# A change to a kernel

A Trainium2 kernel in raw Bass. Each change is traced through the code before it is run; then its result is given, and at the end why.

## The inputs

From the reference program:

~~~python
D_MODEL = 1024
BATCH = 1
SEQ = 256
DEPTH = 2
PLE_DIM = 256
N_MIXERS = 2
D_FF = 2816
FFN_HALF = 0.5
MLA_HEADS = 16
MLA_Q_RANK = 512
MLA_KV_RANK = 256
MLA_NOPE = 64
MLA_ROPE = 32
MLA_V = 64
ROPE_THETA = 10000.0
FOX_HEADS = 16
FOX_HEAD_DIM = 64
Q_BLOCK = 128
EPS = 1e-6
N_MLA_LAYERS = (DEPTH + N_MIXERS - 1) // N_MIXERS
N_FOX_LAYERS = DEPTH // N_MIXERS
DEPTH_2 = 1
BRANCH_W = D_MODEL // 2
POOL_WINDOWS = (2, 4, 8, 16)
N_POOL_GROUPS = len(POOL_WINDOWS)
POOL_GROUP_W = BRANCH_W // N_POOL_GROUPS
DILATED_GROUPS = ((128, 1), (512, 4), (2048, 16))
N_ATT_GROUPS = len(DILATED_GROUPS)
HEAD_DIM = 64
HEADS_PER_GROUP = BRANCH_W // HEAD_DIM
N_ATT_HEADS = N_ATT_GROUPS * HEADS_PER_GROUP
QKV_W = N_ATT_HEADS * HEAD_DIM
NUM_BUCKETS = 32
MAX_DISTANCE = 1024
IN_W = 2 * BRANCH_W + 3 * QKV_W + BRANCH_W + 2 * D_MODEL
RMS_EPS = 1e-6
NEG_INF = -1e30
_drawn_inputs = setup_inputs
def setup_inputs(seed=0):
    out = dict(first_inputs(seed))
    for name, value in second_inputs(seed + 1).items():
        if name != "x":
            out[name + "_2"] = value
    return out
def setup_inputs(seed=0):
    import zlib
    import numpy as np
    out = dict(_drawn_inputs(seed))
    spreads = {}
    factors = {'mla_g_q_lat': 3.292,
     'mla_g_qn': 3.404,
     'mla_g_kn': 3.43,
     'fox_g_qn': 3.068,
     'fox_g_kn': 2.706,
     'norm_gain_2': 3.971,
     'b_gate_2': 28.701,
     'rel_bias_2': 4.641,
     'pool_scale_2': 3.137}
    for name, (base, spread) in spreads.items():
        noise = np.random.default_rng([zlib.crc32(name.encode()), seed]).standard_normal(out[name].shape)
        drawn = base * np.exp(spread * noise) if base else spread * noise
        out[name] = __import__('jax').numpy.asarray(drawn.astype(out[name].dtype))
    for name, factor in factors.items():
        out[name] = (out[name] * factor).astype(out[name].dtype)
    return out
~~~

## The kernel

This version passes the check below. Parts that the changes do not touch are left out, as marked.

~~~python
from contextlib import ExitStack
import numpy as np
import concourse.bass as bass
from concourse import mybir
F32 = mybir.dt.float32
F32R = mybir.dt.float32r
BF16 = mybir.dt.bfloat16
I32 = mybir.dt.int32
ALU = mybir.AluOpType
ACT = mybir.ActivationFunctionType
AX = mybir.AxisListType.X
P = 128
S = 256
NT = S // P
D = 1024
DK = D // P
# ... lines 17 to 28 left out
RING = 4
GC = 2048
# ... lines 31 to 77 left out
    before = {"mla": (1, 1, 1, 0), "fox": (0, 0, 0, 1), "b2": (0, 0, 0, 0)}
# ... lines 79 to 89 left out
def build(nc, I, out):
    with ExitStack() as ctx:
        def sem(name):
            return ctx.enter_context(nc.semaphore(name))
# ... lines 94 to 101 left out
        wh = sb("wh", [P, RING, GC], F32R)
        wl = sb("wl", [P, RING, GC], F32R)
        h = sb("h", [P, NT, D])
        hn = sb("hn", [P, NT, D])
        x_at = top[0]
        xh = sb("xh", [P, DK, S], F32R)
        xl = sb("xl", [P, DK, S], F32R)
# ... lines 109 to 134 left out
            def x(name, shape, dt=F32, offset=None):
                n = int(np.prod(shape[1:])) * (2 if dt == BF16 else 4)
                o = at[0] if offset is None else offset
                at[0] = max(at[0], o + (n + 31) // 32 * 32)
                return nc.alloc_sbuf_tensor_at(name, list(shape), dt, offset=XB + o)
            return x
        x = region()
        ah = x("ah", [P, 2 * FCH, S], F32R)
        al = x("al", [P, 2 * FCH, S], F32R)
        sg = x("sg", [P, 2, NT, 256])
        a_n = x("a_n", [P, 2, NT, 256])
# ... lines 146 to 152 stand in the diff
        qn = x("qn", [P, NT, H * DQ])
        kn = x("kn", [P, NT, H * DQ])
        vn = x("vn", [P, NT, H * HD])
        lat = x("lat", [P, NT, QR + KVR])
        o_l = NT * (H * DQ * 2 + H * HD + QR + KVR) * 4
        lh = x("lh", [P, 6, S], F32R)
        ll = x("ll", [P, 6, S], F32R)
        qkT = x("qkT", [P, 2, 2 * S], offset=o_l)
# ... lines 161 to 184 left out
        zh = x("zh", [P, DK, S], F32R)
        zl = x("zl", [P, DK, S], F32R)
        gts = x("gts", [P, NT, 2 * D])
        o_g = (2 * 3 * NT * 512 + 2 * DK * S) * 4
# ... lines 189 to 204 left out
        mg = x("mg", [P, NT, D])
        fg = x("fg", [P, D])
# ... lines 207 to 215 left out
        acc_t = ctx.enter_context(nc.psum_tensor("acc", [P, NT, 2, 512], F32))
# ... lines 217 to 220 left out
        h_d = nc.dram_tensor("h_by_token", (S, D), F32, kind="Internal")
        def acc(q, t):
            return acc_t[:, t, q % 2, :]
# ... lines 224 to 230 left out
        raw_in = [sem(f"raw_in{i}") for i in range(RING)]
        piece_in = [sem(f"piece_in{i}") for i in range(DK)]
        piece_hi = sem("piece_hi")
        piece_lo = sem("piece_lo")
        warm_set = sem("warm_set")
        hi_done = sem("hi_done")
        lo_done = sem("lo_done")
        w_used = sem("w_used")
        acc_ready = sem("acc_ready")
# ... lines 240 to 245 stand in the diff
        xh_done = sem("xh_done")
        silu_done = sem("silu_done")
        ah_done = sem("ah_done")
        gate_done = sem("gate_done")
        lat_sq = sem("lat_sq")
        lat_rstd = sem("lat_rstd")
        lh_done = sem("lh_done")
        heads_sq = sem("heads_sq")
# ... lines 254 to 284 left out
        def acc_reads(q):
            return 2 * (q // 2) + 2
        def tile_ready(eng, q, t, g, i=0, di=0):
            if t == 0 or g is None:
                eng.wait_ge(acc_ready, q + 1 + di * i)
            else:
                eng.wait_ge(w_used, g + 1 + 2 * di * i)
# ... lines 292 to 310 left out
        def _(sp):
            def room(g, i=0):
                if g >= RING + 2:
                    sp.wait_ge(lo_done, g - RING - 1 + RING * i)
                elif g >= RING:
                    sp.wait_ge(piece_lo, 4 * (g - RING + 1))
            def fetch(g, parts, i=0):
                room(g, i)
                for dst, src in parts:
                    sp.dma_start(dst, src).then_inc(raw_in[g % RING], 16)
# ... lines 321 to 324 left out
            def wide(g, w, row, col=0):
                dst = raw[:, g % RING, :].rearrange("p (k n) -> p k n", k=2)
                src = w[row:row + 256, col:col + D].rearrange("(k p) n -> p k n", p=P)
                fetch(g, [(dst[:, j:j + 1, :], src[:, j:j + 1, :]) for j in range(2)])
            def gate_up(g, w, k, c, i=0):
                dst = raw[:, g % RING, :].rearrange("p (k u n) -> p k u n", k=4, u=2)
                fetch(g, [(dst[:, :, j, :], w[512 * k:512 * k + 512, bass.ds(c * 256 + j * FF, 256)]
                           .rearrange("(k p) n -> p k n", p=P)) for j in range(2)], i)
            def ffn(name, w_in, w_out):
# ... lines 334 to 350 left out
                for c in range(FCH):
                    wide(g0 + 2 * FCH + c, w_out, 256 * c)
            def load_x(t):
                sp.dma_start(h[:, t, :], I["x"][0, t * P:(t + 1) * P, :]).then_inc(x_in[t], 16)
            load_x(0)
            ffn("f0", I["ffn1_w_in"][0], I["ffn1_w_out"][0])
            g = PLAN["mla"][0]
            for k in range(2):
                tall(g + k, I["mla_w_in"][0], 512 * k, QR, LAT - QR)
            for k in range(2):
                tall(g + 2 + k, I["mla_w_in"][0], 512 * k, 0)
            for c in range(2):
                wide(g + 4 + c, I["mla_w_ukv"][0], 0, D * c)
            for c in range(4):
                tall(g + 6 + c, I["mla_w_uq"][0], 0, 4 * DQ * c, 4 * DQ)
            for k in range(4):
                wide(g + 10 + k, I["mla_w_o"][0], 256 * k)
# ... lines 368 to 376 stand in the diff
            for c in range(6):
                for k in range(2):
                    tall(g + 2 * c + k + (c > 0), I["fox_w_in"][0], 512 * k, 512 * c)
                if c == 0:
                    dst = raw[:, (g + 2) % RING, 0:DK * H].rearrange("p (k n) -> p k n", k=DK)
                    src = I["fox_w_in"][0][:, 3 * D:3 * D + H].rearrange("(k p) n -> p k n", p=P)
                    fetch(g + 2, [(dst[:, 4 * j:4 * j + 4, :], src[:, 4 * j:4 * j + 4, :]) for j in range(2)])
            for k in range(4):
                wide(g + 13 + k, I["fox_w_o"][0], 256 * k)
            ffn("f3", I["ffn2_w_in"][1], I["ffn2_w_out"][1])
            ple("p1", 1)
            g = PLAN["b2"][0]
            for c, (what, j) in enumerate(B2_CHUNKS):
                for k in range(2):
                    tall(g + 2 * c + k, I["w_in_2"][0], 512 * k, B2_COL[what] + 512 * j)
            for n, (w, ks) in enumerate([("w_proj_a_2", 2), ("w_proj_b_2", 2), ("w_out_2", 4)]):
                for k in range(ks):
                    wide(g + 32 + 2 * n + k, I[w][0], 256 * k)
# ... lines 395 to 400 left out
        def rows_ready(eng, r, t):
            if r == 0:
                eng.wait_ge(x_in[t], 16)
            elif r in (4, 8):
                eng.wait_ge(h_added, NT * (r // 4 - 1) + t + 1)
            else:
                q = {1: PLAN["f0"][1] + 12, 2: PLAN["mla"][1] + 11 + H, 3: PLAN["f1"][1] + 12,
                     5: PLAN["f2"][1] + 12, 6: PLAN["fox"][1] + 8 + H, 7: PLAN["f3"][1] + 12,
                     9: PLAN["b2"][1] + B2_OUT + 1}[r]
                eng.wait_ge(acc_read[q % 2], acc_reads(q) - 1 + t)
        def x_cols(x, r, k, t):
            if r == 8:
                x = zh if x is xh else zl
# ... lines 414 to 422 left out
        def _(pe):
# ... lines 424 to 427 left out
            def wait_group(g, i=0):
                pe.wait_ge(lo_done, g - 1 + RING * i)
            def open_acc(q, i=0):
                if q >= 2:
                    pe.wait_ge(acc_read[q % 2], acc_reads(q - 2) + 2 * i)
            def open_tile(q, t):
                if q >= 2:
                    pe.wait_ge(acc_read[q % 2], acc_reads(q - 2) - 1 + t)
# ... lines 436 to 438 left out
            def products(dst, hi, lo, rhs_h, rhs_l, first, last):
                pe.matmul(dst, hi, rhs_h, start=first, stop=False)
                pe.matmul(dst, hi, rhs_l, start=False, stop=False)
                return pe.matmul(dst, lo, rhs_h, start=False, stop=last)
            def tall_group(g, q, ah_, al_, k0, kts, n, first, last, x_wait=None):
                s = g % RING
                for k in range(kts):
                    if x_wait:
                        for t in range(NT):
                            x_wait(t, k0 + k)
                    for t in range(NT):
# ... lines 450 to 453 left out
                        if last and t == 0 and k == kts - 1:
                            mm.then_inc(acc_ready, 1)
                mm.then_inc(w_used, 1)
            def wide_tile(g, q, t, ah_, al_, k0, first, last, between=None, x_wait=None):
                s = g % RING
                for k in range(2):
                    if x_wait:
                        x_wait(t, k0 + k)
# ... lines 462 to 470 left out
                    for n in range(2):
                        r = slice(k * D + n * 512, k * D + (n + 1) * 512)
                        mm = pe.matmul(acc(q + n, t), xb, wh[:, s, r], start=False, stop=en)
                        if en and t == 0:
                            mm.then_inc(acc_ready, 1)
                if t == NT - 1:
                    mm.then_inc(w_used, 1)
            def wide_first(g, q, ah_, al_):
                s = g % RING
                for n in range(2):
                    for t in range(NT):
                        open_tile(q + n, t)
                        for k in range(2):
                            r = slice(k * D + n * 512, k * D + (n + 1) * 512)
                            cols = slice(t * P, (t + 1) * P)
                            mm = products(acc(q + n, t), ah_[:, k, cols], al_[:, k, cols], wh[:, s, r], wl[:, s, r],
                                          k == 0, False)
                mm.then_inc(w_used, 1)
            def wide_stage(g0, q, ah_, al_, kts, k_first=0, x_wait=None, between=None, tiled=False):
                if not tiled:
                    open_acc(q)
                    open_acc(q + 1)
                last = kts // 2 - 1
                for t in range(NT):
                    if tiled:
                        open_tile(q, t)
                        open_tile(q + 1, t)
                    for j in range(last + 1):
                        if t == 0:
                            wait_group(g0 + j)
                        wide_tile(g0 + j, q, t, ah_, al_, k_first + 2 * j, j == 0, j == last,
                                  between if t and j == last else None, x_wait)
            def turn(b, cols, src, rows=P, m=ident):
                return pe.transpose(M[0:rows, b, cols], src, m[:, :])
            def turn_rows(name, t, rows=h, opened=None):
                rd = opened or PLAN[name][3]
                for b in (2 * t, 2 * t + 1):
                    open_m(b, rd[b])
                for k in range(DK):
                    o = (k // 2) * P
                    mm = turn(2 * t + k % 2, slice(o, o + P), rows[:, t, k * P:(k + 1) * P])
                    if k >= DK - 2:
                        mm.then_inc(m_ready[2 * t + k % 2], 1)
            def turn_h(name, r):
                def work():
                    rows_ready(pe, r, 0)
                    turn_rows(name, 0)
                return work
            def x_wait(name):
                rd = PLAN[name][3]
                return lambda t, k: pe.wait_ge(m_read[2 * t + k % 2], rd[2 * t + k % 2] + k // 2 + 1)
            def first_fill(name, r, g, q, n=512):
                ready = x_wait(name)
                for t in range(NT):
                    open_tile(q, t)
                    for k in range(DK):
# ... lines 527 to 538 left out
                        if t == 0 and k == DK - 1:
                            mm.then_inc(acc_ready, 1)
                        if t == NT - 1 and k % 4 == 3:
                            mm.then_inc(w_used, 1)
            def ffn(name, nname, r, after, r_after, with_p=None):
# ... lines 544 to 552 left out
                def turn_products(c, i=0):
                    b, q = c % 2, q0 + c
                    pe.wait_ge(acc_read[q % 2], acc_reads(q) + 2 * i)
# ... lines 556 to 598 left out
            def heads(name, nh, dk, q_of, k_of, v_of, qkT_, pr, pT_, ready):
                base = HEADS[name][1]
                sq = PLAN[name][1] + S_FILL[name]
                def step(i):
# ... lines 603 to 611 left out
                    if 0 <= i - 1 < nh:
# ... lines 613 to 622 left out
                        pe.matmul(sc[:, P:3 * P], identb[:, :], causal[:, :],
                                  start=False, stop=True).then_inc(acc_ready, 1)
                    if 0 <= i - 2 < nh:
                        j = i - 2
                        pe.wait_ge(acc_read[(sq + j) % 2], acc_reads(sq + j))
# ... lines 628 to 656 left out
            def turn_latents(ks, fill):
                pe.wait_ge(acc_read[fill % 2], acc_reads(fill))
                for k in ks:
                    if k % 2 == 0:
                        open_m(k // 2, r[k // 2])
                    for t in range(NT):
                        o = (k % 2) * S + t * P
                        mm = turn(k // 2, slice(o, o + P), lat[:, t, k * P:(k + 1) * P])
# ... lines 665 to 667 left out
            for k in range(2):
                wait_group(g + 2 + k)
                tall_group(g + 2 + k, q + 1, xh, xl, 4 * k, 4, QR, k == 0, k == 1)
                if k == 0:
                    turn_latents(range(4, 6), q)
            for c in range(2):
                wide_stage(g + 4 + c, q + 2 + 2 * c, lh, ll, 2, 4,
# ... lines 675 to 685 left out
            def mla_ready(i):
                if i % 8 == 0:
# ... lines 688 to 690 left out
                    pe.wait_ge(acc_read[fill % 2], acc_reads(fill))
            step = heads("mla", H, DQ, lambda i, t: qn[:, t, i * DQ:(i + 1) * DQ],
                         lambda i, t: kn[:, t, i * DQ:(i + 1) * DQ],
                         lambda i, t: vn[:, t, i * HD:(i + 1) * HD], qkT, probs, pT, mla_ready)
            for i in range(H + 3):
                step(i)
            turn_o("mla")
            wide_stage(g + 10, q + 10 + H, xh, xl, DK, 0, o_wait("mla"), turn_h("n2", 2))
            ffn("f1", "n2", 2, "n3", 3, with_p=0)
# ... lines 700 to 710 stand in the diff
            first_fill("n5", 5, g, q)
            open_acc(q + 1)
            wait_group(g + 2)
            tall_group(g + 2, q + 1, xh, xl, 0, DK, H, True, True)
            for c in range(1, 6):
                open_acc(q + 1 + c)
                for k in range(2):
                    wait_group(g + 1 + 2 * c + k)
                    tall_group(g + 1 + 2 * c + k, q + 1 + c, xh, xl, 4 * k, 4, 512, k == 0, k == 1)
# ... lines 720 to 726 left out
            def fox_ready(i):
                if i == 0:
                    pe.wait_ge(m_read[3], r[3] + 1)
                for c in (0, 2, 4):
                    fill = q + fox_fill(c + i // 8)
                    if i % 8 == 0:
                        pe.wait_ge(acc_read[fill % 2], acc_reads(fill))
# ... lines 734 to 739 left out
            wide_stage(g + 13, q + 7 + H, xh, xl, DK, 0, o_wait("fox"), turn_h("n6", 6))
# ... lines 741 to 745 left out
            def even(i):
                if i < NU:
                    grp, n = UNITS[i]
                    for c in B2_QKV[grp][0:2]:
                        fill = q + B2_FILL[c]
                        pe.wait_ge(acc_read[fill % 2], acc_reads(fill))
# ... lines 752 to 767 left out
            def odd(i):
# ... lines 769 to 781 left out
                if i:
# ... lines 783 to 787 left out
                    pe.wait_ge(acc_read[fill % 2], acc_reads(fill))
# ... lines 789 to 807 left out
            def turn_fill(fill, rows):
# ... lines 809 to 813 left out
                mm.then_inc(acc_ready, 1)
            for c in range(len(B2_CHUNKS)):
                open_acc(q + B2_FILL[c])
                if c == 0:
                    rows_ready(pe, 8, 1)
                    turn_rows("n8", 1)
                    ready = x_wait("n8")
# ... lines 821 to 826 left out
                if c == 10:
# ... lines 828 to 835 left out
                    mm.then_inc(acc_ready, 1)
                if c == 11:
                    fill = q + B2_MIX
                    open_acc(fill)
                    pe.wait_ge(acc_read[(q + B2_POOL) % 2], acc_reads(q + B2_POOL))
# ... lines 841 to 844 left out
                    mm.then_inc(acc_ready, 1)
                if c == 12:
                    pe.wait_ge(acc_read[(q + B2_MIX) % 2], acc_reads(q + B2_MIX))
# ... lines 848 to 851 left out
            wide_stage(g + 32, q + B2_PA, yah, yal, 4, 0,
                       lambda t, k: pe.wait_ge(acc_read[(q + B2_YAT) % 2], acc_reads(q + B2_YAT)) if t + k == 0
# ... lines 854 to 857 left out
            wide_stage(g + 34, q + B2_PB, ybh, ybl, 4, 0,
                       lambda t, k: pe.wait_ge(acc_read[(q + B2_YBT) % 2], acc_reads(q + B2_YBT)) if t + k == 0
# ... lines 860 to 864 left out
            wide_stage(g + 36, q + B2_OUT, zh, zl, DK, 0, merged_wait, None, True)
        @block.scalar
        def _(act):
            act.dma_start(ident[:, :], I["c_mats"][0]).then_inc(ident_in, 16)
            act.dma_start(gains[:, :], I["gains"]).then_inc(gains_in, 16)
# ... lines 870 to 872 left out
            def piece(k):
                w = slice(512 * (k % 4), 512 * (k % 4) + 512)
                act.wait_ge(piece_in[k], 16)
                act.activation(wh[:, k // 4, w], raw[:, k // 4, w], ACT.Copy).then_inc(piece_hi, 1)
            def split(g, i=0):
                s, n = g % RING, columns(g)
                act.wait_ge(raw_in[s], raw_at(g) + 32 * i)
                if g >= RING:
                    act.wait_ge(w_used, g - RING + 1 + RING * i)
# ... lines 882 to 891 left out
            def split_to(n):
                for g in range(done[0], min(n, NGROUPS)):
                    split(g)
                done[0] = max(done[0], min(n, NGROUPS))
# ... lines 896 to 899 left out
            def norm(name, r, before=None, gate=False):
                f, rd = PLAN[name][2:]
                for t in range(NT):
                    for k in range(DK):
                        b = 2 * t + k % 2
                        if r + t == 0 and k != 1:
                            piece(max(k - 1, 0))
                        if k < 2:
                            act.wait_ge(m_ready[b], f[b] + 1)
                        else:
                            act.wait_ge(m_read[b], rd[b] + k // 2)
                        c = NORM_GAIN[r] + k
                        act.activation(x_cols(xh, r, k, t), turned(r, k, t), ACT.Copy,
                                       scale=gains[:, c:c + 1]).then_inc(xh_done, 1)
                    if before and t + 1 < NT:
                        before(t + 1)
                    if not gate:
                        squares(r, t)
                        if t + 1 < NT and r:
                            split_to(done[0] + 1)
            def scaled(r, t):
                act.wait_ge(rstd_done, NT * r + t + 1)
                return rstd[:, t:t + 1]
            def ffn(name, r):
                g0, q0, f0, _ = PLAN[name]
                def silus(c, i=0):
                    q, g = q0 + c, g0 + 2 * c + 1
                    for t in range(NT):
# ... lines 928 to 930 left out
                        act.activation(sg[:, c % 2, t, :], acc(q, t)[:, 0:256], ACT.Silu,
                                       scale=rstd[:, t:t + 1]).then_inc(silu_done, 1)
                def round_a(c, i=0):
                    b = c % 2
                    act.wait_ge(m_ready[b], f0[b] + c // 2 + 1 + i)
                    act.activation(ah[:, bass.ds(i * 4 + 2 * c, 2), :],
                                   M[:, b, :].rearrange("p (k n) -> p k n", k=2), ACT.Copy).then_inc(ah_done, 1)
# ... lines 938 to 976 left out
            def round_latents(ks):
                for k in ks:
                    act.wait_ge(m_ready[k // 2], f[k // 2] + 1)
                    c = G_QLAT + k
                    act.activation(lh[:, k, :], M[:, k // 2, (k % 2) * S:(k % 2 + 1) * S], ACT.Copy,
                                   scale=gains[:, c:c + 1]).then_inc(lh_done, 1)
# ... lines 983 to 991 left out
            for c in range(2):
                for n in range(2):
                    fill = q + 2 + 2 * c + n
                    tile_ready(act, fill, 0, g + 4 + c)
                    if c == 0:
                        act.wait_ge(acc_read[fill % 2], acc_reads(fill - 2))
# ... lines 998 to 1005 left out
                for t in range(NT):
                    for n in range(2):
                        fill = q + 2 + 2 * c + n
                        act.wait_ge(acc_read[fill % 2], acc_reads(fill))
                    act.activation(sqb[:, t, 512 * c:512 * c + 512].rearrange("p (h d) -> p h d", d=NOPE),
                                   kn4[:, t, 8 * c:8 * c + 8, 0:NOPE], ACT.Square).then_inc(heads_sq, 1)
            def square_queries(c):
                w = slice(768 * c, 768 * c + 768)
                for t in range(NT):
                    for fill in (PLAN["mla"][1] + 6 + 2 * c, PLAN["mla"][1] + 7 + 2 * c):
                        act.wait_ge(acc_read[fill % 2], acc_reads(fill))
                    act.wait_ge(heads_ss, 2 * NT)
                    act.activation(sqb[:, t, w], qn[:, t, w], ACT.Square).then_inc(heads_sq, 1)
            for c in range(4):
# ... lines 1020 to 1022 left out
                act.activation(qn[:, 0, 384 * c:384 * c + 384], acc(fill, 0)[:, 0:384], ACT.Copy,
                               scale=lrs[:, 0, 0:1]).then_inc(acc_read[fill % 2], 1)
# ... lines 1025 to 1027 left out
            def heads(name, nh, dk, col):
# ... lines 1029 to 1031 left out
                def step(i):
                    if i < nh:
                        tb, tn = i % 2, i // 2
                        act.wait_ge(m_ready[tb], f[tb] + tn + 1)
                        if i >= 2:
                            act.wait_ge(acc_ready, sq + i - 1)
                        act.activation(qkT[0:dk, i % 2, 0:S], M[0:dk, tb, 0:S], ACT.Copy,
                                       scale=headg[0:dk, col:col + 1]).then_inc(m_read[tb], 1)
                    j = i - 1
                    if 0 <= j < nh:
# ... lines 1042 to 1044 left out
                        for t, (a, b) in enumerate(((0, P), (P, 3 * P))):
                            act.activation(probs[:, j % 2, a:b], acc(sq + j, 0)[:, a:b], ACT.Exp,
                                           bias=nmx[:, t, j:j + 1],
                                           scale=hrs[:, t, j:j + 1] if name == "mla" else 1.0,
                                           accum_out=rs[:, t, j:j + 1]).then_inc(acc_read[(sq + j) % 2], 1)
                return step
            def round_rows(fills):
                for b in range(4):
                    act.wait_ge(m_ready[b], fills[b] + 1)
                    t = b // 2
                    act.activation(xh[:, b % 2::2, t * P:(t + 1) * P], M[:, b, :].rearrange("p (k n) -> p k n", k=4),
                                   ACT.Copy).then_inc(oh_done, 1)
# ... lines 1057 to 1060 left out
                    square_queries(1)
                if 1 <= i < 7:
                    split_half((i + 1) % 2)
            round_rows(OT_FILLS["mla"])
            split_to(g + 16)
            norm("n2", 2)
            ffn("f1", 2)
            def ple(name, nname, r, after, r_after):
# ... lines 1069 to 1094 stand in the diff
            g, q, f, r = PLAN["fox"]
            split_to(g + 4)
            for c in range(6):
                e = g + 1 if c == 0 else g + 2 + 2 * c
                fill = q + fox_fill(c)
                if c:
                    split_to(e + 3)
                for t in range(NT):
                    if c == 0 and t:
                        split_to(g + 5)
                    tile_ready(act, fill, t, e)
                    if c < 4:
                        if c >= 2:
                            act.wait_ge(heads_ss, 8 + 2 * (c - 2) + t + 1)
                        act.activation(sqb[:, t, 512 * (c % 2):512 * (c % 2) + 512], acc(fill, t), ACT.Square,
                                       scale=scaled(5, t)).then_inc(heads_sq, 1)
                    else:
                        act.activation(vn[:, t, 512 * (c - 4):512 * (c - 3)], acc(fill, t), ACT.Copy,
                                       scale=rstd[:, t:t + 1]).then_inc(acc_read[fill % 2], 1)
                    if c == 0:
                        if t == 0:
                            act.wait_ge(acc_read[q % 2], acc_reads(q - 2))
                        act.activation(qn[:, t, 0:8 * DF].rearrange("p (h d) -> p h d", d=DF)[:, :, 0:HD],
                                       acc(q, t).rearrange("p (h d) -> p h d", d=HD), ACT.Copy)\
                           .then_inc(acc_read[q % 2], 1)
                if c == 0:
                    act.wait_ge(acc_read[(q + 1) % 2], acc_reads(q + 1))
                    act.activation(fl[:, 1, :, :], fl[:, 0, :, :], ACT.Abs).then_inc(forget_exp, 1)
                    act.wait_ge(forget_exp, 1)
                    act.activation(fl[:, 1, :, :], fl[:, 1, :, :], ACT.Exp, scale=-1.0).then_inc(forget_exp, 1)
# ... lines 1125 to 1133 left out
            norm("n6", 6)
# ... lines 1135 to 1138 left out
            def even(i):
                if i < NU:
                    n = 256 if UNITS[i][0] == 0 else 512
                    act.wait_ge(m_ready[0], hf[0] + 2 * i + 1)
                    act.activation(qT2[:, 0:n], M[:, 0, 0:n], ACT.Copy, scale=HD ** -0.5).then_inc(m_read[0], 1)
                if i:
                    act.wait_ge(m_ready[3], hf[3] + i)
                    act.activation(pT2[:, 1, :], M[:, 3, :], ACT.Copy).then_inc(m_read[3], 1)
            def odd(i):
                if i < NU:
                    grp, n = UNITS[i]
                    for lane in range(2):
                        act.wait_ge(max_done, 2 * H + 2 * i + lane + 1)
                        for m in range(2 if grp == 0 else 4):
                            if grp == 0:
                                t, head, cols = m, 2 * n + lane, slice(m * S, m * S + S)
                            else:
                                t, head, cols = m % 2, 4 * n + 2 * (m // 2) + lane, slice(m * P, m * P + P)
# ... lines 1157 to 1167 left out
            for c, (what, j) in enumerate(B2_CHUNKS):
                fill = q + B2_FILL[c]
                for k in range(2):
# ... lines 1171 to 1178 left out
                    if k == 1:
                        for t in range(NT):
                            if what in ("q", "v"):
                                tile_ready(act, fill, t, g + w)
                                act.activation(qkv[:, j % 2, 0 if what == "q" else 2, t, :], acc(fill, t),
                                               ACT.Copy, scale=scaledp(t)).then_inc(acc_read[fill % 2], 1)
                            elif what in ("a_gate", "b_gp"):
                                tile_ready(act, fill, t, g + w)
                                act.activation((s_a if what == "a_gate" else s_b)[:, t, :], acc(fill, t),
                                               ACT.Silu, scale=scaledp(t)).then_inc(acc_read[fill % 2], 1)
                            elif what == "g":
                                act.wait_ge(acc_read[fill % 2], acc_reads(fill) - 1 + t)
                                part = gts[:, t, 512 * j:512 * j + 512]
                                act.activation(part, part, ACT.Sigmoid).then_inc(gate_done, 1)
# ... lines 1193 to 1201 left out
                if c == 12:
                    pf = q + B2_YAT
                    for k in range(4):
                        act.wait_ge(acc_ready, pf + 1)
                        act.activation(yah[:, k, :], acc(pf, k // 2)[:, (k % 2) * S:(k % 2 + 1) * S], ACT.Copy,
                                       scale=gains[:, G_POOL + k:G_POOL + k + 1]).then_inc(oh_done, 1)
                if c == 14:
                    pf = q + B2_YBT
                    for b in range(2):
                        act.wait_ge(acc_ready, pf + 1)
                        act.activation(ybh[:, 2 * b:2 * b + 2, :], acc(pf, b).rearrange("p (k n) -> p k n", k=2),
                                       ACT.Copy).then_inc(oh_done, 1)
            split_to(g + 39)
            for b in range(4):
# ... lines 1216 to 1219 left out
                act.activation(zh[:, b % 2::2, t * P:(t + 1) * P], M[:, b, :].rearrange("p (k n) -> p k n", k=4),
                               ACT.Copy).then_inc(oh_done, 1)
# ... lines 1222 to 1224 left out
        def _(dve):
            done = [2]
            steps = [0]
            def link(ins):
                steps[0] += 1
                ins.then_inc(v_step, 1)
                dve.wait_ge(v_step, steps[0])
# ... lines 1232 to 1236 left out
            def split(g, i=0):
                s, n = g % RING, columns(g)
                dve.wait_ge(hi_done, g - 1 + RING * i)
# ... lines 1240 to 1249 left out
            def split_to(n):
                for g in range(done[0], min(n, NGROUPS)):
                    split(g)
                done[0] = max(done[0], min(n, NGROUPS))
            def rest(name, r, t):
                for k in range(DK):
# ... lines 1256 to 1258 left out
                    dve.wait_ge(xh_done, NT * DK * r + DK * t + k + 1)
                    c = NORM_GAIN[r] + k
                    dve.scalar_tensor_tensor(x_cols(xl, r, k, t), turned(r, k, t), gains[:, c:c + 1],
                                             x_cols(xh, r, k, t).bitcast(F32),
                                             ALU.mult, ALU.subtract).then_inc(m_read[b], 1)
            def scaled(r, t):
                dve.wait_ge(rstd_done, NT * r + t + 1)
                return rstd[:, t:t + 1]
# ... lines 1267 to 1379 left out
            for t in range(NT):
                dve.wait_ge(lat_sq, 2 * t + 2)
                dve.tensor_scalar(kpe[:, t, :], acc(q, t)[:, KVR:KVR + ROPE], scaled(1, t), None, ALU.mult)
                dve.tensor_scalar(lat[:, t, QR:QR + KVR], acc(q, t)[:, 0:KVR], rstd[:, t:t + 1], None,
                                  ALU.mult).then_inc(acc_read[q % 2], 1)
# ... lines 1385 to 1407 left out
            dve.wait_ge(acc_read[q % 2], acc_reads(q))
# ... lines 1409 to 1424 left out
            def scale_keys(c):
                for t in range(NT):
# ... lines 1427 to 1430 left out
                    dve.tensor_tensor(kv[:, :, NOPE:DQ], kpe[:, t, :].unsqueeze(1).to_broadcast([P, 8, ROPE]),
                                      by.to_broadcast([P, 8, ROPE]), ALU.mult).then_inc(heads_ready, 1)
# ... lines 1433 to 1444 left out
            for c in range(4):
# ... lines 1446 to 1448 left out
                dve.tensor_scalar(qn[:, 1, 384 * c:384 * c + 384], acc(fill, 1)[:, 0:384], lrs[:, 0, 1:2], None,
                                  ALU.mult).then_inc(acc_read[fill % 2], 1)
# ... lines 1451 to 1455 left out
            def heads(name, nh, dk, col):
                f, r = HEADS[name]
                sq = PLAN[name][1] + S_FILL[name]
                def step(i):
                    j = i - 1
                    if 0 <= j < nh:
                        dve.wait_ge(acc_ready, sq + j + 1)
                        sc = acc(sq + j, 0)
                        if name == "mla":
# ... lines 1465 to 1469 left out
                            dve.tensor_tensor(nmx[:, :, j], mx, hrs[:, 0:NT, j], ALU.mult).then_inc(max_done, 1)
# ... lines 1471 to 1474 left out
                    if i < nh:
                        tb, tn = i % 2, i // 2
                        dve.wait_ge(m_ready[tb], f[tb] + tn + 1)
                        if i >= 2:
                            dve.wait_ge(acc_ready, sq + i - 1)
                        dve.wait_ge(m_read[tb], r[tb] + 2 * tn + 1)
                        dve.tensor_scalar(qkT[0:dk, i % 2, S:2 * S], M[0:dk, tb, S:2 * S],
                                          headg[0:dk, col:col + 1], None, ALU.mult).then_inc(m_read[tb], 1)
                    j = i - 2
                    if 0 <= j < nh:
# ... lines 1485 to 1488 left out
                        dve.wait_ge(acc_read[(sq + j) % 2], acc_reads(sq + j))
                        dve.reciprocal(rin[:, :, j:j + 1], rs[:, :, j:j + 1]).then_inc(rin_done, 1)
                    j = i - 3
                    if 0 <= j < nh:
                        dve.wait_ge(m_ready[3], f[3] + j + 1)
                        dve.wait_ge(rin_done, (0 if name == "mla" else H) + j + 1)
                        dve.tensor_tensor(hn[:, :, j * HD:(j + 1) * HD],
                                          M[:, 3, 0:2 * HD].rearrange("p (t d) -> p t d", t=NT),
                                          rin[:, :, j:j + 1].to_broadcast([P, NT, HD]), ALU.mult)\
                           .then_inc(m_read[3], 1)
                return step
            def rest_rows(done):
                for b in range(4):
                    t = b // 2
                    dve.wait_ge(oh_done, done + b + 1)
                    dve.tensor_tensor(xl[:, b % 2::2, t * P:(t + 1) * P],
                                      M[:, b, :].rearrange("p (k n) -> p k n", k=4),
                                      xh[:, b % 2::2, t * P:(t + 1) * P].bitcast(F32), ALU.subtract)\
                       .then_inc(m_read[b], 1)
            def attention_out(name, step, g, q, o, r, nname):
# ... lines 1509 to 1518 left out
                rest(nname, r, 0)
                residual(q, g + o + 3, 1.0, 1)
                split_to(done[0] + 1)
                rest(nname, r, 1)
            attention_out("mla", heads("mla", H, DQ, 1), g, q + 10 + H, 10, 2, "n2")
            ffn("f1", 2, "n3")
            def ple(name, nname, r, after):
                g, q, _, _ = PLAN[name]
# ... lines 1527 to 1542 stand in the diff
                split_to(done[0] + 1)
            ple("p0", "n3", 3, "n4")
            ffn("f2", 4, "n5")
            g, q, f, r = PLAN["fox"]
            split_to(g + 4)
            def sum_heads(c):
                for t in range(NT):
                    dve.wait_ge(heads_sq, 8 + 2 * c + t + 1)
# ... lines 1551 to 1553 left out
            def scale_heads(c):
                dst, fill = (qf, kf)[c // 2], q + fox_fill(c)
                if c == 0:
                    dve.wait_ge(acc_read[fill % 2], acc_reads(fill))
                for t in range(NT):
                    dve.wait_ge(heads_rstd, 8 + 2 * c + t + 1)
                    o = dst[:, t, 8 * (c % 2):8 * (c % 2) + 8, 0:HD]
                    e = dve.tensor_tensor(o, o if c == 0 else heads3(acc(fill, t), HD),
                                          hrs[:, t, 8 * (c % 2):8 * (c % 2) + 8].unsqueeze(2).to_broadcast([P, 8, HD]),
                                          ALU.mult)
# ... lines 1564 to 1569 left out
            for t in range(NT):
                tile_ready(dve, q + 1, t, g + 2)
                dve.scalar_tensor_tensor(fl[:, 0, t, :], acc(q + 1, t)[:, 0:H], scaled(5, t), bf[:, :],
                                         ALU.mult, ALU.add).then_inc(acc_read[(q + 1) % 2], 1)
# ... lines 1574 to 1578 left out
            for c in range(1, 4):
# ... lines 1580 to 1584 left out
                if c == 1:
# ... lines 1586 to 1590 left out
                    dve.tensor_scalar(kf[:, :, :, HD + 1], dec, -1.0, None, ALU.mult).then_inc(m_read[3], 1)
# ... lines 1592 to 1665 left out
            for c, (what, j) in enumerate(B2_CHUNKS):
# ... lines 1667 to 1686 left out
                if c == 11:
                    pf = q + B2_MIX
                    for t in range(NT):
                        tile_ready(dve, pf, t, None)
                        dve.wait_ge(acc_read[(q + B2_FILL[10]) % 2], acc_reads(q + B2_FILL[10]))
# ... lines 1692 to 1720 left out
            for t in range(NT):
                for n in range(2):
                    fill = q + B2_PB + n
                    tile_ready(dve, fill, t, g + 35)
                    cols = slice(512 * n, 512 * n + 512)
# ... lines 1726 to 1745 left out
        def _(pool):
            steps = [0]
            def link(ins):
                steps[0] += 1
                ins.then_inc(p_step, 1)
                pool.wait_ge(p_step, steps[0])
# ... lines 1752 to 1754 left out
            def norm(r):
                for t in range(NT):
                    pool.wait_ge(sq_done, NT * r + t + 1)
                    inverse_rms(rstd[:, t:t + 1], ssq[:, t:t + 1], 1, D, rstd_done)
# ... lines 1759 to 1921 left out
def kernel(**inputs):
# ... lines 1923 to 1937 left out
    feed, I = {}, {}
    for name, a in arrays.items():
        feed[f"in_{name}_dram"] = a
        I[name] = nc.dram_tensor(f"in_{name}_dram", a.shape, mybir.dt.from_np(a.dtype), kind="ExternalInput").ap()
# ... lines 1942 to 1945 left out
~~~

## The check

Each version is built for the chip and then run in the instruction-level simulator with its race detector on. The run must end, and the outputs must be finite and agree with the reference within bounds. A version can fail by a data race, a semaphore race, a deadlock, NaN or inf, wrong values, a read of memory that it has not written, or a refusal by the build. The simulator fills memory that was never written with NaN and refuses most reads of bytes that still belong to an earlier tile.

## Change 1, to the kernel above

~~~diff
--- before.py
+++ after.py
@@ -146,7 +146,6 @@
         p_n = x("p_n", [P, NT, PLE])
         ph = x("ph", [P, 2, S], F32R)
         pl = x("pl", [P, 2, S], F32R)
-        pp = x("pp", [P, NT, D])
         x = region()
         gate = x("gate", [P, NT, D])
         x = region()
@@ -240,6 +239,7 @@
         acc_read = [sem(f"acc_read{i}") for i in range(2)]
         m_ready = [sem(f"m_ready{i}") for i in range(4)]
         m_read = [sem(f"m_read{i}") for i in range(4)]
+        proj_ready = sem("proj_ready")
         h_added = sem("h_added")
         sq_done = sem("sq_done")
         rstd_done = sem("rstd_done")
@@ -368,9 +368,9 @@
             ffn("f1", I["ffn2_w_in"][0], I["ffn2_w_out"][0])
             def ple(name, i):
                 g = PLAN[name][0]
-                wide(g, I["ple_w_proj"][i], 0)
                 for k in range(4):
-                    wide(g + 1 + k, I["ple_w_gate"][i], 256 * k)
+                    wide(g + k, I["ple_w_gate"][i], 256 * k)
+                wide(g + 4, I["ple_w_proj"][i], 0)
             ple("p0", 0)
             ffn("f2", I["ffn1_w_in"][1], I["ffn1_w_out"][1])
             g = PLAN["fox"][0]
@@ -700,11 +700,26 @@
             def ple(name, nname, r, after, r_after):
                 g, q, _, _ = PLAN[name]
                 fr = PLAN["f1" if name == "p0" else "f3"][3][2]
-                wide_stage(g, q, ph, pl, 2, 0, lambda t, k: pe.wait_ge(m_read[2], fr + 1) if t + k == 0 else None,
-                           None, True)
-                rows_ready(pe, r, 1)
-                turn_rows(nname, 1)
-                wide_stage(g + 1, q + 2, xh, xl, DK, 0, x_wait(nname), turn_h(after, r_after), True)
+                ready = x_wait(nname)
+                def gate_wait(t, k):
+                    if t == 0 and k == DK - 2:
+                        rows_ready(pe, r, 1)
+                        turn_rows(nname, 1)
+                    ready(t, k)
+                wide_stage(g, q, xh, xl, DK, 0, gate_wait, None, True)
+                wait_group(g + 4)
+                pe.wait_ge(m_read[2], fr + 1)
+                s = (g + 4) % RING
+                for t in range(NT):
+                    for n in range(2):
+                        open_tile(q + 2 + n, t)
+                        for k in range(2):
+                            if t + n + k == 3:
+                                turn_h(after, r_after)()
+                            w = slice(k * D + n * 512, k * D + (n + 1) * 512)
+                            mm = products(acc(q + 2 + n, t), ph[:, k, t * P:(t + 1) * P], pl[:, k, t * P:(t + 1) * P],
+                                          wh[:, s, w], wl[:, s, w], k == 0, k == 1)
+                        mm.then_inc(acc_ready if t == 0 else (proj_ready, w_used)[n], 1)
             ple("p0", "n3", 3, "n4", 4)
             ffn("f2", "n4", 4, "n5", 5)
             g, q, f, r = PLAN["fox"]
@@ -1069,26 +1084,16 @@
                 g, q, _, _ = PLAN[name]
                 def sigmoids(t):
                     for n in range(2):
-                        fill = q + 2 + n
-                        tile_ready(act, fill, t, g + 4)
-                        act.activation(gate[:, t, 512 * n:512 * n + 512], acc(fill, t), ACT.Sigmoid,
-                                       scale=scaled(r, t)).then_inc(acc_read[fill % 2], 1)
-                def project(t):
-                    for t in range(NT):
-                        split_to(g + 3 + t)
-                        for n in range(2):
-                            tile_ready(act, q + n, t, g)
-                            if t == 0:
-                                act.wait_ge(acc_read[(q + n) % 2], acc_reads(q + n - 2))
-                            act.activation(pp[:, t, 512 * n:512 * n + 512], acc(q + n, t), ACT.Copy)\
-                               .then_inc(acc_read[(q + n) % 2], 1)
-                norm(nname, r, project, True)
-                split_to(g + 5)
+                        tile_ready(act, q + n, t, g + 3)
+                        act.activation(gate[:, t, 512 * n:512 * n + 512], acc(q + n, t), ACT.Sigmoid,
+                                       scale=scaled(r, t)).then_inc(acc_read[(q + n) % 2], 1)
+                norm(nname, r, lambda t: split_to(g + 4), True)
                 for t in range(NT):
                     squares(r, t)
                 sigmoids(0)
                 split_to(g + 7)
-                norm(after, r_after, sigmoids)
+                sigmoids(1)
+                norm(after, r_after)
             ple("p0", "n3", 3, "n4", 4)
             ffn("f2", 4)
             norm("n5", 5)
@@ -1527,16 +1532,22 @@
                 def embed(t):
                     for n in range(2):
                         fill = q + 2 + n
+                        if t == 0:
+                            dve.wait_ge(acc_ready, fill + 1)
+                        elif n == 0:
+                            dve.wait_ge(proj_ready, 1 if name == "p0" else 2)
+                        else:
+                            dve.wait_ge(w_used, g + 5)
+                        dve.wait_ge(acc_read[(q + n) % 2], acc_reads(q + n) - 1 + t)
+                        cols = slice(512 * n, 512 * n + 512)
+                        dve.tensor_tensor(gate[:, t, cols], acc(fill, t), gate[:, t, cols], ALU.mult)\
+                           .then_inc(acc_read[fill % 2], 1)
                         dve.wait_ge(acc_read[fill % 2], acc_reads(fill) - 1 + t)
-                        dve.wait_ge(acc_read[(q + n) % 2], acc_reads(q + n))
-                        cols = slice(512 * n, 512 * n + 512)
-                        link(dve.tensor_tensor(gate[:, t, cols], gate[:, t, cols], pp[:, t, cols], ALU.mult))
                         e = dve.tensor_tensor(h[:, t, cols], h[:, t, cols], gate[:, t, cols], ALU.add)
                         if n:
                             e.then_inc(h_added, 1)
-                split_to(g + 5)
+                split_to(g + 7)
                 embed(0)
-                split_to(g + 7)
                 rest(after, r + 1, 0)
                 embed(1)
                 rest(after, r + 1, 1)
~~~

### Trace

1. The hunks in order.
   - SBUF: `pp` [P, NT, D] is removed; `ph`, `pl` and `gate` stay.
   - Semaphores: `proj_ready` is added.
   - SP: the four gate groups become g to g+3, and the projection group becomes g+4.
   - PE: the gate stage runs first into fills q, q+1, with `turn_rows(nname, 1)` moved inside it. The projection follows into q+2, q+3, using `acc_ready`, `proj_ready` and `w_used`.
   - ACT: `project` is removed. `sigmoids` reads q, q+1 and waits on group g+3; `sigmoids(1)` moves ahead of the next norm.
   - DVE: `embed` multiplies the PSUM projection by `gate`, increments `acc_read` itself, then adds into `h`. `split_to(g + 7)` moves up.

2. Group numbering. SP fetches gates at g..g+3 with rows 256*k, and the projection at g+4. PE uses `wide_stage(g, ..., DK, 0, ...)`, whose j = 0..3 uses g..g+3, then `wait_group(g + 4)`. Five groups stay five, and `split_to(g + 7)` still reaches two groups into the next stage. This closes.

3. Projection arithmetic. For k = 0, 1 the slice is `k * D + n * 512`, matching `wide`'s (k n) layout. `k == 0` starts and `k == 1` stops each tile. `w_used` is incremented once, at t=1, n=1. `acc_ready` is incremented for both fills at t=0. This closes.

4. Does `proj_ready` count correctly? It is incremented once per ple, at t=1, n=0. DVE waits for 1 in p0 and 2 in p1. PE is the only incrementer, so this closes.

5. Are the `embed` operands legal? `tensor_tensor` takes `acc(fill, t)` from PSUM and `gate` from SBUF, in fp32. The Trainium skill's PSUM page permits VectorE one PSUM tensor input, so this closes. The in-place product is followed by a wait at `acc_reads(fill) - 1 + t` before `gate` is read again.

6. Can the moved turn block itself? At t=0, j=3, PE passes `wait_group(g + 3)` before `gate_wait(0, 6)` issues `turn_rows(nname, 1)`. ACT supplies the high half through `lambda t: split_to(g + 4)` between its two tiles.
   The low half comes from DVE. In `attention_out` the sequence ends with `split_to(done[0] + 1)` and then `rest(nname, r, 1)`. If `ffn` does the same and has reached only g+2, then `rest` for t=1 waits on the turn, the turn waits on group g+3, and group g+3 waits on DVE.
   The DVE `ffn` lines are left out, so how many groups it has split by then is not shown. The later DVE `split_to(g + 4)` for fox hints at fewer than four, but does not settle it. This stays an open risk of a hang.

7. Accumulator counts. `acc_reads(q) = 2*(q//2) + 2`. Take q even and let R = acc_reads(q-2), the value of `acc_read[0]` before the stage. Then `acc_reads(q)` = R+2 and `acc_reads(q+2)` = R+4. Fills q and q+2 share the two banks `acc_t[:, t, 0]`.

8. Does dropping `act.wait_ge(acc_read[(q + n) % 2], acc_reads(q + n - 2))` let ACT mix with the preceding residual reads? Gate tile 0 can be finished only after `rows_ready(pe, r, 1)`, which waits on the last ffn fill's t=1 read of one parity. On the other parity `open_tile(q + n, 0)` alone needs only R-1, and the order of the residual's reads is left out. The next steps do not rely on this point.

9. The first three of the four increments of `acc_read[0]` in the stage, and the waits between them:
   - ACT `sigmoids(0)`, n=0, raises it to R+1.
   - PE `open_tile(q + 2, 0)` waits for `acc_reads(q) - 1` = R+1 and computes projection tile 0. `acc_ready` reaches q+3.
   - DVE `embed(0)`, n=0, waits for `acc_ready` at q+3, and for `acc_read` at `acc_reads(q) - 1 + 0` = R+1. Its multiply then increments `acc_read[0]`.
   - ACT `sigmoids(1)`, n=0, also increments `acc_read[0]`.
   
   The wait in `embed(0)` requires only the first sigmoid. DVE's increment and ACT's second one may therefore land in either order.

10. Does another line order them? ACT runs `sigmoids(0)`, `split_to(g + 7)`, `sigmoids(1)`. DVE runs `split_to(g + 7)` before `embed(0)`. DVE's low split of g+6 therefore follows ACT's high split of g+6, but that high split precedes `sigmoids(1)` on ACT, so it proves nothing about the sigmoid's completion.
    PE finishes gate tile 1 before the projection, which makes the sigmoid's input ready but not read. DVE's second wait, `acc_reads(fill) - 1` = R+3, does demand all three increments, but it stands after the multiply has already incremented.

11. What consumes the ambiguous value? At t=1, n=0, PE calls `open_tile(q + 2, 1)`, which waits for `acc_reads(q) - 1 + 1` = R+2. The intended increments are both ACT reads of fill q. One ACT read and DVE's read of q+2 tile 0 also make R+2.
    PE may then start the projection in `acc_t[:, 1, 0]` while `sigmoids(1)` still has to read gate tile 1 there. The same happens at n=1 on `acc_read[1]`. In the removed version every increment for q through q+3 came from ACT in program order, so the count was unambiguous there.

12. Could `gate` be read too early at t=1? `embed(1)` waits for `acc_reads(q + n)` = R+2. By then `embed(0)` has passed R+3 on the same semaphore, so both sigmoids are complete. This closes. The fault is confined to PE's wait and the bank it opens.

13. Remaining places. `turn_h` sits at t=n=k=1, after `open_tile(q + 3, 1)`, and waits through `rows_ready(pe, 4, 0)` for the first `h_added` of `embed(0)`. `embed(0)` needs projection tile 0 only, so no cycle appears there. ACT's splits of g+4..g+6 need gate groups used at t=1, which does not depend on `sigmoids(1)`. Removing `pp` only lowers space.

14. Weighing. The printed lines leave PE's R+2 wait satisfiable by either ACT's second read or DVE's first, with nothing ordering the two increments. That exists on every schedule, and the overwrite of gate tile 1 is its consequence. The hang of step 6 would be met earlier but depends on lines left out. The forecast is failure as a semaphore race on `acc_read`, with a hang as the main alternative.

Verdict before the run: it fails with a semaphore race (chance of passing: 8 in 100).

### Result

The version failed with a semaphore race.

~~~text
SemaphoreRace: DVE (I-9201) increments semaphore 127:acc_read0 from 56 to 57 and is not ordered after PE (I-2997)'s wait for it >= 56, which can be met by Activation (I-7302) (incremented it to 56) and also by this update: on hardware the wait may pass after either.
~~~

## Trying a fix

Steps 9 to 11 found this fault. In p0, fill q is 54 and R is 54: PE's wait for 56 is open_tile(q + 2, 1), Activation's increment to 56 is sigmoids(1), and DVE's step from 56 to 57 is embed(0)'s multiply.

~~~diff
--- before.py
+++ after.py
@@ -1539,5 +1539,5 @@
                         else:
                             dve.wait_ge(w_used, g + 5)
-                        dve.wait_ge(acc_read[(q + n) % 2], acc_reads(q + n) - 1 + t)
+                        dve.wait_ge(acc_read[(q + n) % 2], acc_reads(q + n))
                         cols = slice(512 * n, 512 * n + 512)
                         dve.tensor_tensor(gate[:, t, cols], acc(fill, t), gate[:, t, cols], ALU.mult)\
~~~

Both sigmoids of a fill now precede DVE's first increment, so PE's R+2 can count only Activation's reads, on both parities and in both ple stages. The new dependence of embed(0) on sigmoids(1) closes no printed cycle: gate tile 1 and the splits up to g+6 need nothing from embed. What remains is a fault hidden behind this one, such as step 8's residual order or a wait in lines left out. Chance of passing: 82 in 100.

The patched version passed the check.

The run confirms that the one changed wait cures the fault, on both parities and in both ple stages; it was not run on a chip. It gives up only the overlap of `embed(0)`'s multiply with `sigmoids(1)`.

The forecast's "new dependence of embed(0) on sigmoids(1)" is not new as a whole: the second wait, `acc_reads(fill) - 1 + t`, already held `embed(0)`'s adds for both sigmoids. Only the multiply's is new.

## Why change 1 failed

The rule: for a wait for at least a count, an increment that it did not count must be ordered after the wait, or after the increments that it counted. DVE's first multiply was ordered after neither.

Before the change ACT alone made these increments, in `project` and then `sigmoids`, so its program order protected PE's wait.

On a chip the result could be wrong (not run). If DVE came first, PE could start the projection in `acc_t[:, 1, 0]` while `sigmoids(1)` still had to read it. The Trainium skill's PSUM page reports errors and wrong data for TensorE writes against ScalarE reads in one bank and quadrant.

The trace in hindsight. Steps 9 to 11 decided it and hold.

Step 13 is false where it says "`embed(0)` needs projection tile 0 only". Its second wait, `acc_reads(fill) - 1 + t`, is R+3 at t=0 and also needs both sigmoid increments, as step 10 itself notes. No cycle follows, since `sigmoids(1)` does not wait for `embed`.

Steps 6 and 8 rested on left-out lines. The patched version keeps the moved turn block and the dropped ACT wait and passes, so neither the hang of step 6 nor the doubt of step 8 shows in the simulator.

To carry over. When a change moves some increments of a shared counting semaphore from one engine to another, check for every wait value which increments could make it up, and that each increment which the wait does not count is ordered after the wait or after the increments that it counts.
